# A change to a kernel

A Trainium2 kernel in raw Bass. Each change is traced through the code before it is run; then its result is given, and at the end why.

## The inputs

From the reference program:

~~~python
D_MODEL = 1024
BATCH = 1
SEQ = 512
DEPTH = 2
GRID_W = 64
CTX_LEN = 256
BRANCH_W = D_MODEL // 2
N_BRANCH = 3
M_HEADS = 4
M_DV = BRANCH_W // M_HEADS
M_DQK = M_DV // 2
M_CHUNK = 128
M_INIT = -1e30
POOL_GROUPS = 4
POOL_GC = BRANCH_W // POOL_GROUPS
POOL_WINDOWS = (2, 4, 8, 16)
NA_HEADS = 8
NA_DH = BRANCH_W // NA_HEADS
NA_KH = 8
NA_KW = 16
N_EXPERTS = 16
EXPERT_FF = D_MODEL
EC_FACTOR = 2
ROPE_BASE = 10000.0
RMS_EPS = 1e-6
N_MOD = 6
SPLIT_SIZES = (M_HEADS * M_DQK, M_HEADS * M_DQK, M_HEADS * M_DV, M_HEADS * M_DV, 4 * M_HEADS,
               POOL_GROUPS * POOL_GC, NA_HEADS * NA_DH, NA_HEADS * NA_DH, NA_HEADS * NA_DH,
               N_BRANCH * D_MODEL)
PROJ_W = sum(SPLIT_SIZES)
kernel_name = 'hybrid_mlstm_pool_natten_ecmoe_dit'
_drawn_inputs = setup_inputs
def setup_inputs(seed: int = 0) -> dict:
    key = jax.random.key(seed)
    ks = jax.random.split(key, 20)
    f32 = jnp.float32
    def nrm(k, shape, scale):
        return jax.random.normal(k, shape, f32) * scale
    D = D_MODEL
    lin = jnp.linspace(3.0, 6.0, M_HEADS, dtype=f32)
    gb_base = jnp.zeros((4, M_HEADS), f32).at[1].set(lin).at[3].set(lin)
    return {
        'x': nrm(ks[0], (BATCH, SEQ, D), 1.0),
        'c': nrm(ks[1], (BATCH, D), 1.0),
        'ctx': nrm(ks[2], (BATCH, CTX_LEN, D), 1.0),
        'c_ctx': nrm(ks[3], (D,), 1.0),
        'norm_gain': 1.0 + nrm(ks[4], (DEPTH, 4, D), 0.05),
        'ada_w': nrm(ks[5], (DEPTH, D, N_MOD * D), 0.5 * D ** -0.5),
        'ada_b': nrm(ks[6], (DEPTH, N_MOD * D), 0.02),
        'w_in': nrm(ks[7], (DEPTH, D, PROJ_W), D ** -0.5),
        'mlstm_gate_bias': gb_base[None] + nrm(ks[8], (DEPTH, 4, M_HEADS), 0.1),
        'pool_w': nrm(ks[9], (DEPTH, POOL_GROUPS, POOL_GC, POOL_GC), POOL_GC ** -0.5),
        'pool_scale': 1.0 + nrm(ks[10], (DEPTH, BRANCH_W), 0.1),
        'na_rpb': nrm(ks[11], (DEPTH, NA_HEADS, 2 * NA_KH - 1, 2 * NA_KW - 1), 0.1),
        'w_branch': nrm(ks[12], (DEPTH, N_BRANCH, BRANCH_W, D), BRANCH_W ** -0.5),
        'w_out': nrm(ks[13], (DEPTH, D, D), D ** -0.5),
        'router_w': nrm(ks[14], (DEPTH, D, N_EXPERTS), D ** -0.5),
        'w_gate': nrm(ks[15], (DEPTH, N_EXPERTS, D, EXPERT_FF), D ** -0.5),
        'w_up': nrm(ks[16], (DEPTH, N_EXPERTS, D, EXPERT_FF), D ** -0.5),
        'w_down': nrm(ks[17], (DEPTH, N_EXPERTS, EXPERT_FF, D), EXPERT_FF ** -0.5),
    }
def setup_inputs(seed=0):
    import zlib
    import numpy as np
    out = dict(_drawn_inputs(seed))
    spreads = {}
    factors = {'na_rpb': 3.789}
    for name, (base, spread) in spreads.items():
        noise = np.random.default_rng([zlib.crc32(name.encode()), seed]).standard_normal(out[name].shape)
        drawn = base * np.exp(spread * noise) if base else spread * noise
        out[name] = __import__('jax').numpy.asarray(drawn.astype(out[name].dtype))
    for name, factor in factors.items():
        out[name] = (out[name] * factor).astype(out[name].dtype)
    return out
~~~

## The kernel

This version passes the check below. Parts that the changes do not touch are left out, as marked.

~~~python
import concourse.bass as bass
from concourse import mybir
from contextlib import ExitStack
F32 = mybir.dt.float32
F32R = mybir.dt.float32r
U32 = mybir.dt.uint32
ALU = mybir.AluOpType
ACT = mybir.ActivationFunctionType
AX = mybir.AxisListType
D, S, CTX, DEPTH = 1024, 512, 256, 2
TOK = S + CTX
P = 128
KD = D // P
LT, CT = S // P, CTX // P
NT = LT + CT
# ... lines 16 to 23 left out
NE, FF = 16, 1024
# ... lines 25 to 30 left out
CI, CU, CL, CMF, CMB, CNM, CED, CCOS, CSIN, CSEL = 0, 128, 256, 384, 512, 640, 768, 832, 1088, 1344
# ... lines 32 to 64 left out
def build(nc, A, out):
    ctx = ExitStack()
    with ctx:
# ... lines 68 to 70 left out
        def sem(name):
            if name not in made:
                made[name] = ctx.enter_context(nc.semaphore(name))
            return made[name]
# ... lines 75 to 78 left out
        x_raw = sb("x_sb", NT * D)[:, :]
        x_sb = x_raw.rearrange("p (t d) -> p t d", t=NT)
# ... lines 81 to 84 left out
        zone = sb("zone", ZW)
# ... lines 86 to 119 left out
        ident = cst[:, CI:CI + P]
# ... lines 121 to 139 left out
        held = [x_raw[:, 4096:5120], x_raw[:, 5120:6144], cst[:, 128:1152], small[:, at[0]:at[0] + 1024]]
# ... lines 141 to 207 left out
        grow = cut(zone, 26900, "p (s d) -> p s d", 2048, s=2)
# ... lines 209 to 214 left out
        xn = cut(zone, 12288, "p (t d) -> p t d", 6144, t=NT)
# ... lines 216 to 229 left out
        aexp = cut(zone, 25900, "p (t e) -> p t e", NT * NE, t=NT)
        asum, arec = cut(zone, 26000, None, NT), cut(zone, 26010, None, NT)
        xe = cut(zone, 18432, None, 1024)
        gained_last = [x_raw[:, 4096:5120], x_raw[:, 5120:6144], zone[:, 16384:17408], zone[:, 17408:18432]]
# ... lines 234 to 239 stand in the diff
        xeT = cut(zone, 19456, "p (k c) -> p k c", 768, k=KD)
        gsil = cut(zone, 20224, None, 768)
        hidm = cut(zone, 20992, None, 768)
        hidL = cut(zone, 21760, "p (b g m) -> p b g m", 512, b=4, g=2)
        hidC = cut(zone, 22272, "p (b g m) -> p b g m", 256, b=2, g=4)
        ytm = cut(zone, 22528, None, 768)
# ... lines 246 to 252 stand in the diff
        rooms = [cut(area, o, "p (e k c) -> p e k c", 1024 * n, e=2 * n, k=KD) for area, o, n in ROOMS]
        pidx = cut(zone, 26700, None, 8).bitcast(U32)
        PAIRS_AT = {0: (0, None), 1: (1, 2), 2: (3, 4), 3: (5, 6), 4: (7, None)}
        def pair_ps(p):
# ... lines 257 to 260 left out
        def bank(j):
            return PS[j // 2][:, (j % 2) * 512:(j % 2) * 512 + 512]
        v_dram = [dram(f"v_dram{l}", (S, BW)) for l in range(DEPTH)]
        xn_dram = [dram(f"xn_dram{l}", (TOK, D)) for l in range(DEPTH)]
        x_dram = [dram(f"x_dram{l}", (S, D)) for l in range(DEPTH)]
# ... lines 266 to 286 left out
        moe_base = []
        for l in range(DEPTH):
# ... lines 289 to 302 left out
            moe_base.append(list(filled))
# ... lines 304 to 306 left out
        SPLITS = [(name, half) for name in ("qk", "v", "o", "kn", "qn", "vn", "pu") for half in HALVES.get(name, (0, 1))] \
# ... lines 308 to 316 left out
        def w_ready(s):
            return sem(f"w_ready{s}")
        released = {}
        def n1_dve(l, what, n):
            return 18 * l + {"rstd": n + n // 2 + 1, "xn": n + n // 2 + 2, "scale": 10, "low": 11 + n}[what]
# ... lines 322 to 369 left out
        def _(pe):
            mm, tr = nc.tensor.matmul, nc.tensor.transpose
            def unit(key):
                src, slot, count, _, _ = units[key]
                pe.wait_ge(w_ready(slot), 16 * count)
# ... lines 375 to 410 left out
            for l in range(DEPTH):
# ... lines 412 to 418 left out
                def early_columns(tiles=range(NT)):
                    for t in tiles:
                        if t % 2:
                            pe.wait_ge(sem("n1_dve"), n1_dve(l, "xn", t))
# ... lines 423 to 476 left out
                def gate_sums():
# ... lines 478 to 480 left out
                    mm(b7[:, 144:192], ones[:, :], lf[:, :, 0:24], start=True, stop=True).then_inc(sem("gate_pe"), 1)
                def gate_rows():
                    pe.wait_ge(sem("gate_dve"), gate_dve(l, "ga"))
                    tr(b7[0:64, 192:320], ga.rearrange("p r c -> p (r c)"), ident).then_inc(sem("gate_pe"), 1)
                def maxima_back():
                    pe.wait_ge(sem("gate_dve"), gate_dve(l, "cm"))
                    mm(b7[:, 320:384], amx[0:64, 0:1].to_broadcast([64, P]), ident[0:64, 0:64], start=True, stop=True)
                    tr(b7[:, 384:448], cm, ident[0:64, 0:64]).then_inc(sem("gate_pe"), 1)
                def u_rows():
                    pe.wait_ge(sem("gate_dve"), gate_dve(l, "gexp"))
                    tr(b7[0:64, 192:320], ucol.rearrange("p r c -> p (r c)"), ident).then_inc(sem("gate_pe"), 1)
# ... lines 492 to 812 left out
                def sums(t):
                    pe.wait_ge(sem("lg4"), l * PER["lg4"] + t + 1)
                    mm(bank(7)[:, t * NE:(t + 1) * NE], lg4[t % 2], cst[:, CSEL:CSEL + NE], start=True, stop=True)                        .then_inc(sem("logit"), 1)
# ... lines 816 to 877 left out
                pair = ident[0:2 * NE, 0:2 * NE]
                tr(bank(1)[0:ns, 0:2 * NE], tif[:, 0:ns], pair)
                for x in range(2):
                    for g in range(len(SETS[l])):
                        c = (1 + 2 * x + g) * 2 * NE
                        i = tr(bank(1)[:, c:c + 2 * NE], twide[:, x, g, :], pair)
# ... lines 884 to 888 left out
                def gather_T(e, add_):
                    pe.wait_ge(sem("xe_in"), l * PER["xe_in"] + 16 * e + 16 * (1 + add_))
                    pe.sem_inc(sem("turn"), 1)
                    for k in range(KD):
                        i = tr(PS[0][:, k * 128:k * 128 + ns], rows_of(k), ident[0:ns, 0:ns])
# ... lines 894 to 902 left out
                def in_half(s, gi, rows=None):
# ... lines 904 to 906 left out
                    for k in range(4 * (s % 2), 4 * (s % 2) + 4):
                        for j in range(G):
                            i = mm(bank(((2, 4), (3, 5))[s // 2][gi])[j * M:(j + 1) * M, 0:W], xeT[:, k, c0:c0 + M],
                                   w[k % 4][:, j * W:(j + 1) * W], start=(k == 0), stop=(k == KD - 1))
                    return i
                def unit_in(e, s):
                    held_one = not first and s == 0
                    pe.wait_ge(w_ready(s), e * 16 + 16 * (moe_base[l][s] + (0 if held_one else 1)))
                def out_half(s, gi, at_=None):
                    w = (slot_ap(s) if at_ is None else at_).rearrange("p (k n) -> p k n", k=4)
                    _, _, M, G, _ = SETS[l][gi]
                    W = D // G
                    for k in range(4 * (s % 2), 4 * (s % 2) + 4):
                        for j in range(G):
                            i = mm(bank((3, 5)[gi])[j * M:(j + 1) * M, 0:W],
                                   hidL[:, k % 4, k // 4, :] if gi == 0 else hidC[:, k % 2, k // 2, :],
                                   w[:, k % 4, j * W:(j + 1) * W], start=(k == 0), stop=(k == KD - 1))
                    return i
                def place(e, t):
                    pe.wait_ge(sem("oh_add"), 4 * e + (t + 1))
                    pe.sem_inc(sem("turn"), 1)
                    for j in range(2):
                        i = mm(bank(HOT_BANKS[t % 2][j]), oh[64 * j:64 * j + 64, t * P:(t + 1) * P],
                               ytm[64 * j:64 * j + 64, 0:512], start=True, stop=True)
                    i.then_inc(sem("oh_mm"), 1)
                def pair_T(p):
# ... lines 933 to 936 left out
                    for k in range(KD):
                        i = tr(pair_ps(p)[:, k * P:(k + 1) * P], pairs[p][:, 512 * (k // 4) + k % 4:512 * (k // 4) + 512:4], ident)
                    i.then_inc(sem("xe_T"), 1)
                def expert(e, hot, turns=(None, None)):
                    pe.wait_ge(sem("xeT"), l * PER["xeT"] + e + 1)
                    for s in (0, 2):
                        if s == 2 and hot and turns[0]:
                            pair_T(turns[0])
                        if s == 2:
                            pe.wait_ge(sem("ytm"), l * PER["ytm"] + e + 1)
                            pe.sem_inc(sem("turn"), 1)
                            if hot:
                                pe.wait_ge(sem("oh"), e + 1)
                                pe.sem_inc(sem("turn"), 1)
                        for half in range(2):
                            if hot and s == 2:
                                place(e, half)
                            use_held = not (first or hot) and s + half == 0
# ... lines 955 to 964 left out
                    if hot:
                        place(e, 2)
# ... lines 967 to 969 left out
                    if hot and turns[0]:
                        pe.wait_ge(sem("xp_a"), turns[0] + 1)
                    pe.wait_ge(sem("hid"), l * PER["hid"] + e + 2)
                    for b in range(4):
                        i = tr(bank(6)[:, b * P:(b + 1) * P], hidm[:, b:512:4] if near_rows(l) else hidm[:, b * P:(b + 1) * P], ident)
                    i.then_inc(sem("hid_T"), 1)
                    if hot:
                        place(e, 3)
                    if first:
# ... lines 979 to 981 left out
                        for b in range(2):
                            i = tr(bank(7)[:, b * P:(b + 1) * P], hidm[:, 512 + b * P:512 + (b + 1) * P], ident)
                        i.then_inc(sem("hid_Tc"), 1)
                    pe.wait_ge(sem("hidL"), l * PER["hidL"] + e + 1)
                    pe.sem_inc(sem("turn"), 1)
# ... lines 987 to 993 stand in the diff
                        pe.wait_ge(sem("hidC"), e + 1)
                        pe.sem_inc(sem("turn"), 1)
                        for s in (4, 5):
                            out_half(s, 1).then_inc(sem("unit_done"), 1)
                def last_expert(e):
# ... lines 999 to 1031 stand in the diff
                    for e, turns in PAIRS_AT.items():
                        expert(e, e > 0, turns)
                        if turns[1]:
                            pair_T(turns[1])
                with pe.Fori(0 if first else len(PAIRS_AT), NE if first else NE - 1) as e:
# ... lines 1037 to 1040 left out
        def _(act):
# ... lines 1042 to 1047 left out
            def split(l, h):
                _, slot, count, _, _ = units[(l,) + SPLITS[h]]
                act.wait_ge(w_ready(slot), 16 * count)
                A_(unit_hi(slot, ring_r), unit_lo(slot), ACT.Copy).then_inc(sem("w_hi"), 1)
            def ada_rows(l, g, b):
                act.wait_ge(sem("ada_done"), 12 * l + 4 * g + 4)
                A_(modr[g], bank(b).rearrange("p (u n) -> p u n", u=4), ACT.Copy).then_inc(sem("ada_rows"), 1)
# ... lines 1055 to 1063 left out
            for l in range(DEPTH):
# ... lines 1065 to 1069 left out
                def row_root(t):
                    link(A_(junk, x_sb[:, t, :], ACT.Square, accum_out=ssx[:, t:t + 1]))
                    A_(ssx[:, t:t + 1], ssx[:, t:t + 1], ACT.Sqrt, bias=epsc, scale=1.0 / D).then_inc(sem("n1_ss"), 1)
                def row_scaled(t):
                    act.wait_ge(sem("n1_dve"), n1_dve(l, "rstd", t))
                    A_(xn[:, t, :], x_sb[:, t, :], ACT.Copy, scale=rstd[:, t:t + 1]).then_inc(sem("n1_xn"), 1)
# ... lines 1076 to 1083 left out
                else:
                    A_(amx, epsc, ACT.Sqrt)
                    for t in range(NT + 1):
                        if t < NT:
                            act.wait_ge(sem(f"moe_in{t}"), 16)
                            link(A_(junk, xn[:, t, :], ACT.Square, accum_out=ss[:, t:t + 1]))
# ... lines 1090 to 1099 left out
                for k in range(KD):
# ... lines 1101 to 1105 left out
                    A_(hi_r[:, k, :], PS[N1_PS[l][k]][:, 0:TOK], ACT.Copy).then_inc(sem("h_hi"), 1)
                split(l, 2)
                act.wait_ge(sem("narrow"), l + 1)
                A_(part, PS[3][:, 0:TOK], ACT.Copy).then_inc(sem("part"), 1)
# ... lines 1110 to 1115 left out
                for t in range(NT):
                    act.wait_ge(sem("proj"), l * PER["proj"] + t + 1)
                    if t < nt(l):
                        A_(qk_tm[:, t, 0:256], bank(QK_BANKS[t])[:, 0:256], ACT.Copy, scale=DK ** -0.5)
                    A_(qk_tm[:, t, 256:512], bank(QK_BANKS[t])[:, 256:512], ACT.Copy).then_inc(sem("proj_out"), 1)
# ... lines 1121 to 1134 left out
                def turned(j):
# ... lines 1136 to 1138 left out
                    if c < nt(l):
                        A_(qT[:, :, c * P:(c + 1) * P], b4[:, 0:2, :], ACT.Copy)
                    A_(kT[:, :, c * P:(c + 1) * P], b4[:, 2:4, :], ACT.Copy).then_inc(sem("qkT"), 1)
# ... lines 1142 to 1218 left out
                for f in KN_ORDER[l]:
                    act.wait_ge(sem("np"), l * PER["np"] + g + 1)
                    A_(knT[:, f, :], PS[f][:, 0:TOK], ACT.Copy).then_inc(sem("np_out"), 1)
# ... lines 1222 to 1245 left out
                def rows_B(grp):
# ... lines 1247 to 1249 left out
                    A_(rowB[grp % 2], bank(6 + grp % 2)[:, 256:512], ACT.Copy).then_inc(sem("a_B"), 1)
# ... lines 1251 to 1253 left out
                for t in range(NT):
# ... lines 1255 to 1257 left out
                    A_(vstage[t % 2] if t < LT else vctx[:, t - LT, :], bank(VN_BANKS[t]), ACT.Copy).then_inc(sem("np_out"), 1)
# ... lines 1259 to 1261 left out
                for n in range(len(steps)):
# ... lines 1263 to 1268 left out
                    A_(prT[n % 2][0][:, lo:512], bank(4)[:, lo:512], ACT.Copy).then_inc(sem("a_pT0"), 1)
# ... lines 1270 to 1275 left out
                for n, f in enumerate(POOL_ORDER):
# ... lines 1277 to 1280 left out
                    act.drain().then_inc(sem("pu"), 1)
# ... lines 1282 to 1285 left out
                def branch_hi(b, k):
                    A_(br_hi(b)[:, k, 0:TW(l)], brT[:, b, k, 0:TW(l)], ACT.Copy).then_inc(sem("br_hi"), 1)
                def split_branch(q):
                    act.wait_ge(sem(f"mg_in{q % 2}"), 16 * (6 * l + q // 2 + 1))
                    A_(branch_w(q, True, ring_r), branch_w(q, False), ACT.Copy).then_inc(sem("w_hi"), 1)
# ... lines 1291 to 1293 left out
                for n in range(3 * KD):
# ... lines 1295 to 1309 left out
                    if n in (19, 21):
                        act.wait_ge(sem("x_back"), l * PER["x_back"] + 32)
                        A_(wo_hi(0, n // 21), wo_lo(0, n // 21, False), ACT.Copy).then_inc(sem("br_hi"), 1)
                def wout_hi(h):
                    act.wait_ge(w_ready(1), 16 * units[l, "wout", 1][2])
                    A_(wo_hi(1, h), wo_lo(1, h, False), ACT.Copy).then_inc(sem("br_hi"), 1)
                act.wait_ge(sem("mg_added"), (l + 1) * PER["mg_added"])
                for t in WA_ORDER[:1 + nt(l)]:
                    if t is None:
                        act.wait_ge(sem("end_dve"), end_dve(l, "acc7"))
                        A_(hi_r[:, KD - 1, 0:TW(l)], acc[:, KD - 1, 0:TW(l)], ACT.Copy).then_inc(sem("wa_hi"), 1)
                        wout_hi(0)
                        wout_hi(1)
                    else:
                        A_(hi_r[:, 0:KD - 1, t * P:(t + 1) * P], acc[:, 0:KD - 1, t * P:(t + 1) * P], ACT.Copy)\
                            .then_inc(sem("wa_hi"), 1)
                A_(amx, epsc, ACT.Sqrt)
                def x_half(t):
# ... lines 1328 to 1330 left out
                    A_(xT[t % 2][:, 0:4, :], bank(4).rearrange("p (k t) -> p k t", k=4), ACT.Copy).then_inc(sem("xT_a"), 1)
                def x_scaled(t):
# ... lines 1333 to 1335 left out
                    A_(xst[t % 2], x_sb[:, t, :], ACT.Copy, scale=rstx[:, t:t + 1]).then_inc(sem("xst"), 1)
# ... lines 1337 to 1341 left out
                def x_square(t):
                    act.wait_ge(sem("x_new"), l * PER["x_new"] + t + 1)
                    link(A_(yjunk, x_sb[:, t, :], ACT.Square, accum_out=ssx[:, t:t + 1]))
                    A_(ssx[:, t:t + 1], ssx[:, t:t + 1], ACT.Sqrt, bias=epsc, scale=1.0 / D).then_inc(sem("n2_ss"), 1)
                def quarters(t):
# ... lines 1347 to 1349 left out
                    A_(lg4[t % 2], bank(6)[:, 0:P], ACT.Copy).then_inc(sem("lg4"), 1)
# ... lines 1351 to 1372 left out
                for s in range(len(streams(l))):
                    act.wait_ge(sem("end_pe"), end_pe(l, ("grow0", "grow1")[s]))
                    i = A_(grow[:, s, :], PS[2 + s][:, :], ACT.Copy)
                i.then_inc(sem("end_act"), 1)
                ns = nslot[l]
                act.drain().then_inc(sem("ytm"), 1)
                def act_expert(e, turn=None):
# ... lines 1380 to 1392 left out
                    A_(hidL.rearrange("p b g m -> p (b g m)"), bank(6), ACT.Copy).then_inc(sem("hidL"), 1)
# ... lines 1394 to 1397 left out
                    i = A_(ytm[:, 0:512], bank(3), ACT.Copy, scale=gcur[:, 0:1])
                    if first:
                        i = A_(ytm[:, 512:768], bank(5)[:, 0:256], ACT.Copy, scale=gcur[:, 1:2])
                    i.then_inc(sem("ytm"), 1)
                def pair_in(p):
                    act.wait_ge(sem("xe_T"), l * PER["xe_T"] + 2 + p)
                    A_(*pair_copy(p), ACT.Copy).then_inc(sem("xp_a"), 1)
                if not first:
                    for e, turns in PAIRS_AT.items():
                        act_expert(e, turns[0])
                        if turns[1]:
                            pair_in(turns[1])
                with act.Fori(0 if first else len(PAIRS_AT), NE if first else NE - 1) as e:
# ... lines 1411 to 1429 stand in the diff
                    A_(ssx[:, 1:2], bank(6)[:, 0:1], ACT.Sqrt, bias=epsc, scale=1.0 / D).then_inc(sem("fix_act"), 1)
        @block.vector
        def _(dve):
            V = nc.vector
# ... lines 1434 to 1445 left out
            def in_scale(l, i):
                gcol = pcol[l][:, 16:48].rearrange("p (g k) -> p g k", g=4)
                link(V.tensor_tensor(cA[i], modc[l][:, 24 * i + 8:24 * i + 16, :],
                                     gcol[:, 2 * i, :].unsqueeze(2).to_broadcast([P, 8, 2]), ALU.mult))
            def first_scale(l, b):
# ... lines 1451 to 1455 left out
                link(V.tensor_tensor(cA[0].rearrange("p (q u) s -> p u q s", u=4), src[:, :, 2:4],
                                     gcol[:, 0, :].rearrange("p (q u) -> p u q", u=4).unsqueeze(3).to_broadcast([P, 4, 2, 2]), ALU.mult))
            def out_gain(l, i):
                gcol = pcol[l][:, 16:48].rearrange("p (g k) -> p g k", g=4)
                link(V.tensor_tensor(cG[i], modc[l][:, 24 * i + 16:24 * i + 24, :],
                                     gcol[:, 2 * i + 1, :].unsqueeze(2).to_broadcast([P, 8, 2]), ALU.mult))
            def add_experts(l, t):
                if l == 0:
                    dve.wait_ge(sem(f"moe_in{t}"), 16)
                if t == 0:
                    dve.drain()
                V.tensor_tensor(gained[t % 2], xn[:, t, :], grow[:, t // LT, :], ALU.mult)
                dve.wait_ge(sem("n3_ss"), l * PER["n3_ss"] + t + 1)
                link(V.reciprocal(rstd[:, t:t + 1], ss[:, t:t + 1]))
                V.scalar_tensor_tensor(x_sb[:, t, :], gained[t % 2], rstd[:, t:t + 1], x_sb[:, t, :], ALU.mult, ALU.add)\
# ... lines 1471 to 1482 left out
            for l in range(DEPTH):
# ... lines 1484 to 1492 left out
                def row_scaled(t):
# ... lines 1494 to 1496 left out
                    if t % 2:
                        V.tensor_scalar(xn[:, t, :], x_sb[:, t, :], rstd[:, t:t + 1], None, ALU.mult).then_inc(sem("n1_dve"), 1)
# ... lines 1499 to 1511 left out
                def low_parts(k):
                    dve.wait_ge(sem("h_hi"), l * PER["h_hi"] + k + 1)
                    if k == 0 and not first:
                        dve.wait_ge(sem("x_out"), 16 * LT)
                    V.tensor_tensor(lo_r[:, k, :], PS[N1_PS[l][k]][:, 0:TOK], hi_r[:, k, :].bitcast(F32), ALU.subtract)\
                        .then_inc(sem("n1_dve"), 1)
                for k in range(KD):
                    dve.wait_ge(sem("n1_T"), l * KD + k + 1)
                    V.tensor_scalar(PS[N1_PS[l][k]][:, S:TOK], PS[N1_PS[l][k]][:, S:TOK], cA[0][:, k, 1:2], cS(l, 0)[:, k, 1:2],
                                    ALU.mult, ALU.add).then_inc(sem("n1_colC"), 1)
# ... lines 1522 to 1535 left out
                for r in range(2):
                    i = V.scalar_tensor_tensor(steps4(gt1)[:, r], g4[:, r, :, 4:8], -1.0, g4[:, r, :, 4:8], ALU.mult, ALU.max)
# ... lines 1538 to 1541 left out
                dve.drain()
# ... lines 1543 to 1553 left out
                dve.drain().then_inc(sem("gate_dve"), 1)
# ... lines 1555 to 1560 left out
                dve.drain()
# ... lines 1562 to 1564 left out
                dve.drain()
# ... lines 1566 to 1569 left out
                dve.drain().then_inc(sem("gate_dve"), 1)
# ... lines 1571 to 1652 left out
                def fin(grp):
# ... lines 1654 to 1662 left out
                    V.tensor_tensor(dst, src, mul, ALU.mult).then_inc(sem("a_fin"), 1)
# ... lines 1664 to 1712 left out
                dve.drain()
                for n, gi in enumerate(POOL_ORDER):
# ... lines 1715 to 1726 left out
                    dve.drain()
# ... lines 1728 to 1743 left out
                for n in range(3 * KD):
# ... lines 1745 to 1751 left out
                    V.tensor_tensor(dst[:, 0:TW(l)], sg[f % 2][:, 0:TW(l)], PS[(f % 2) * 2][:, 0:TW(l)],
                                    ALU.mult).then_inc(sem("mg_free"), 1)
# ... lines 1754 to 1828 left out
                for j in range(8):
# ... lines 1830 to 1833 left out
                    if j % 4 == 3:
                        V.max_index(ti[:, o8:o8 + 8], tv[:, o8:o8 + 8], affT)
                        dve.drain()
# ... lines 1837 to 1845 left out
                for g, (s, c0, M, G, _) in enumerate(SETS[l]):
                    wv = twide.rearrange("p x g (j m) -> p x g j m", m=M)
                    V.tensor_copy(wv[:, 0, g], top_v[:, 0:M].unsqueeze(1).to_broadcast([2 * NE, G, M]))
                    for j in range(G):
                        i = V.tensor_scalar(wv[:, 1, g, j], tif[:, 0:M], float(G) if first else 1.0,
                                            float(j) if first else 0.0, ALU.mult, ALU.add)
# ... lines 1852 to 1866 left out
                else:
# ... lines 1868 to 1871 left out
                    dve.drain().then_inc(sem("icur"), 1)
                    V.tensor_copy(gval[:, 0, :], bank(1)[:, 32:48])
                    V.tensor_copy(idxf, bank(1)[:, 96:112]).then_inc(sem("icur"), 1)
                    dve.drain()
                    for j in range(2):
                        i = V.tensor_scalar(lrow_f[64 * j:64 * j + 64, :], idxf[64 * j:64 * j + 64, NE - 1:NE], 2.0, float(j), ALU.mult, ALU.add)
# ... lines 1878 to 1880 left out
                def modulate(ps):
                    for s, c0, cw in [(0, 0, 64)] + ([(1, 64, 32)] if first else []):
                        V.tensor_tensor(xeT[:, :, c0:c0 + cw], ps[:, :, c0:c0 + cw],
                                        eA[:, :, s:s + 1].to_broadcast([P, KD, cw]), ALU.mult)
                    dve.drain()
# ... lines 1886 to 1889 left out
                dve.drain().then_inc(sem("hid"), 1)
                if first:
                    dve.drain().then_inc(sem("hid_c"), 1)
# ... lines 1893 to 1899 left out
                def placed(e, t):
                    dve.wait_ge(sem("oh_mm"), 4 * e + (t + 1) - 4)
                    for j in range(2):
                        i = V.tensor_tensor(xn[:, t, 512 * j:512 * j + 512], xn[:, t, 512 * j:512 * j + 512],
                                            bank(HOT_BANKS[t % 2][j]), ALU.add)
                    i.then_inc(sem("oh_add"), 1)
                if not first:
                    dve.drain().then_inc(sem("oh"), 1)
                    dve.drain().then_inc(sem("oh_add"), 6)
                    dve.wait_ge(sem("fills_in"), 16 * NT + 16)
                def expert(e, col, hot, ps, ready=None):
# ... lines 1911 to 1916 left out
                    else:
                        dve.wait_ge(sem("ytm"), l * PER["ytm"] + e + 1)
                        V.tensor_copy(gcur[:, 0:1], gval[:, 0, col]).then_inc(sem("iprev"), 1)
                        if hot:
# ... lines 1921 to 1927 left out
                    V.tensor_tensor(hidm[:, 0:512], gsil[:, 0:512], bank(3), ALU.mult).then_inc(sem("hid"), 1)
                    if first:
                        dve.wait_ge(sem("unit_done"), 6 * e + 4)
                        dve.wait_ge(sem("gsil_c"), e + 1)
                        V.tensor_tensor(hidm[:, 512:768], gsil[:, 512:768], bank(5)[:, 0:256], ALU.mult)\
# ... lines 1933 to 1937 left out
                    else:
                        if hot:
                            placed(e, 2)
                            placed(e, 3)
                        V.tensor_copy(idx1, idxf[:, col])
                        dve.drain()
                        V.tensor_scalar(oh, iota, idx1, None, ALU.is_equal).then_inc(sem("oh"), 1)
# ... lines 1945 to 1949 left out
                if first:
                    with dve.Fori(0, NE) as e:
                        expert(e, bass.ds(e, 1), False, turned_ps)
                else:
                    expert(0, slice(0, 1), False, rooms[0][:, 0], 1)
                    dve.wait_ge(sem("unit_done"), l * PER["unit_done"] + 6)
                    V.memset(xn[:, 0:LT, :], 0.0)
                    dve.drain()
                    at_e = 0
                    for room, (_, _, n) in zip(rooms, ROOMS):
                        end_e = min(at_e + 2 * n, NE - 1)
                        with dve.Fori(max(at_e, 1), end_e) as e:
                            expert(e, bass.ds(e, 1), True, room[:, bass.ds(e - at_e, 1)].rearrange("p o k c -> p (o k) c"),
                                   len(pairs) if at_e else e)
                        at_e = end_e
# ... lines 1965 to 1997 stand in the diff
                    link(V.reciprocal(rstd[:, LT:LT + 1], ssx[:, 1:2]))
                    dve.wait_ge(sem("xe_in"), l * PER["xe_in"] + 32)
                    V.scalar_tensor_tensor(x15, g15, rstd[:, LT:LT + 1], x15, ALU.mult, ALU.add).then_inc(sem("fix_dve"), 1)
        @block.gpsimd
        def _(pool):
            G = nc.gpsimd
            def split(l, h, parts=1):
                slot = units[(l,) + SPLITS[h]][1]
                if h < 2:
                    pool.wait_ge(w_ready(slot), 16 * units[(l,) + SPLITS[h]][2])
# ... lines 2008 to 2017 left out
            for l in range(DEPTH):
                first = l == 0
                if not first:
                    pool.wait_ge(sem("n1_dve"), n1_dve(l, "xn", NT - 1))
# ... lines 2022 to 2031 left out
                def weighted(n):
# ... lines 2033 to 2035 left out
                    G.tensor_tensor(vws[n % 2], v_ext[:, (FW, BWD)[r][st]], xp1[:, r, 4 * st:4 * st + 4].unsqueeze(2)
                                    .to_broadcast([P, MH, 129]), ALU.mult).then_inc(sem("m_vw"), 1)
# ... lines 2038 to 2120 left out
                if not first:
# ... lines 2122 to 2130 left out
                    pool.wait_ge(sem("x_out"), 16 * LT * 2)
                    G.indirect_dma_start(x15, None, half_rows(x_dram[0]),
                                         bass.IndirectOffsetOnAxis(ap=lrow[:, 0:1], axis=0)).then_inc(sem("xe_in"), 16)
                    pool.wait_ge(sem("fix_dve"), 3)
                    pool.wait_ge(sem("x_out"), 16 * LT * 3)
# ... lines 2136 to 2139 left out
                pool.drain().then_inc(sem("ig_free"), 1)
# ... lines 2141 to 2161 left out
        def _(sp):
            last = [None] * 6
            def load(key):
# ... lines 2165 to 2169 left out
                sp.dma_start(dst.rearrange("p (k n) -> p k n", k=nk), src).then_inc(w_ready(slot), 16)
                last[slot] = released[key]
            for l in range(DEPTH):
# ... lines 2173 to 2199 left out
                for key in [k_ for k_ in units if k_[0] == l and k_[1] not in ("bg", "wout") and not early(k_)]:
# ... lines 2201 to 2206 left out
                    if key == (0, "ada", 0, 0):
                        sp.dma_start(x_sb[:, 0:LT, :], A["x"][0].rearrange("(t p) d -> p t d", p=P)).then_inc(sem("x_in"), 16)
                        sp.dma_start(x_sb[:, LT:NT, :], A["ctx"][0].rearrange("(t p) d -> p t d", p=P)).then_inc(sem("x_in"), 16)
# ... lines 2210 to 2239 left out
                for s, t0, t1 in [(0, 0, LT), (1, LT, NT)][:len(streams(l))]:
                    src = (A["x"][0], A["ctx"][0])[s] if l == 0 else x_dram[l]
                    sp.dma_start(x_sb[:, t0:t1, :], src.rearrange("(t p) d -> p t d", p=P)).then_inc(sem("x_back"), 16)
                def rows_src(src):
                    return src.rearrange("o (p k) n -> p (o k) n", p=P) if near_rows(l) else src.rearrange("o (k p) n -> p (o k) n", p=P)
                if l > 0:
                    rows = rows_src(A["w_gate"][l][0:1, 0:512, :])
                    sp.dma_start(x_raw[:, 4096:6144].rearrange("p (k n) -> p k n", k=2), rows[:, 0:2, :]).then_inc(sem("early_in"), 16)
# ... lines 2248 to 2255 left out
                def expert_unit(e, s, at_=None):
                    w, c = exp_src[s]
                    src = w[l][bass.ds(e, 1), c:c + 512, :]
                    if near_rows(l):
                        sp.dma_start(slot_ap(s) if at_ is None else at_, src.rearrange("o (p k) n -> p (o k n)", p=P)).then_inc(w_ready(s), 16)
                    else:
                        sp.dma_start(slot_ap(s).rearrange("p (k n) -> p k n", k=4),
                                     src.rearrange("o (k p) n -> p (o k) n", p=P)).then_inc(w_ready(s), 16)
                def keep_x(t):
                    sp.wait_ge(sem("x_new"), l * PER["x_new"] + t + 1)
                    sp.dma_start(x_dram[0][t * P:(t + 1) * P, :], x_sb[:, t, :]).then_inc(sem("x_out"), 16)
# ... lines 2267 to 2269 left out
                for s in range(6):
                    if s < 3:
                        sp.wait_ge(sem(last[s][0]), last[s][1])
                    elif s == 4 and l > 0:
                        keep_x(LT - 1)
# ... lines 2275 to 2286 stand in the diff
                            sp.wait_ge(sem(f"xn_out{x}"), l * PER["xn_out"] + 8 * nt(l))
                        sp.wait_ge(sem("logit"), l * PER["logit"] + nt(l))
                        if l == 0:
                            sp.wait_ge(sem("xe_in"), 16)
                    if s in (0, 2):
                        w, e = exp_src[s][0], (l if s == 0 else 0)
                        sp.dma_start(slot_ap(s)[:, 0:2048].rearrange("p (k n) -> p k n", k=2),
                                     rows_src(w[l][e:e + 1, 0:512, :])[:, 0:2, :]).then_inc(w_ready(s), 16)
                    else:
                        expert_unit(0, s)
                if near_rows(l):
                    sp.dma_start(iota, A["iota"]).then_inc(sem("fills_in"), 16)
                def refill(e, n=6, s0=0):
                    for s in range(s0, n):
                        sp.wait_ge(sem("unit_done"), l * PER["unit_done"] + 6 * e + (s - 5))
# ... lines 2302 to 2316 stand in the diff
                    for j in range(3):
                        load((l + 1, "ada", l + 1, j))
                if l == 0:
                    for t in range(nt(l)):
                        if t % LT == 0:
                            sp.wait_ge(sem(("y_lat", "y_ctx")[t // LT]), 16 * NE)
                        sp.dma_start(xn[:, t, :], moe_dram[t // LT][t % LT * P:(t % LT + 1) * P, :]).then_inc(sem(f"moe_in{t}"), 16)
                if l + 1 < DEPTH:
# ... lines 2325 to 2328 left out
                    for t in range(LT):
                        sp.wait_ge(sem("x_tile"), l * PER["x_tile"] + t + 1)
                        sp.dma_start(x_dram[l + 1][t * P:(t + 1) * P, :], x_sb[:, t, :]).then_inc(sem("x_out"), 16)
            for t in range(LT):
                sp.wait_ge(sem("x_tile"), (DEPTH - 1) * PER["x_tile"] + t + 1)
                sp.dma_start(out[0, t * P:(t + 1) * P, :], x_sb[:, t, :]).then_inc(sem("x_out"), 16)
            sp.wait_ge(sem("x_out"), 16 * LT * 3)
# ... lines 2336 to 2338 left out
def kernel(**inputs):
# ... lines 2340 to 2349 left out
    arrays["iota"] = np.tile(np.arange(S, dtype=np.float32)[None], (P, 1))
# ... lines 2351 to 2356 left out
~~~

## The check

Each version is built for the chip and then run in the instruction-level simulator with its race detector on. The run must end, and the outputs must be finite and agree with the reference within bounds. A version can fail by a data race, a semaphore race, a deadlock, NaN or inf, wrong values, a read of memory that it has not written, or a refusal by the build. The simulator fills memory that was never written with NaN and refuses most reads of bytes that still belong to an earlier tile.

## Change 1, to the kernel above

~~~diff
--- before.py
+++ after.py
@@ -234,6 +234,7 @@
         lrow = cut(zone, 26710, None, 1).bitcast(U32)
         lrow_f = cut(zone, 26712, None, 1)
         x15, sum15, y15, g15, grow15 = [cut(zone, 29744 + 512 * i, None, 512) for i in range(5)]
+        oh15 = y15
         both_halves = cut(zone, 32304, None, P)
         ohT = cut(zone, 32432, "p (t m) -> p t m", 4 * 64, t=LT)
         gained = [cut(zone, 19456 + 1024 * i, None, 1024) for i in range(2)]
@@ -246,7 +247,7 @@
         oh = cut(zone, 23296, None, S)
         iota = cut(zone, 28976, None, S)
         idxf, idx1 = cut(zone, 26620, None, NE), cut(zone, 26640, None, 1)
-        FIRST_DOWN = {4: x_raw[:, 0:4096], 5: zone[:, 12288:16384]}
+        FIRST_DOWN = {5: zone[:, 12288:16384]}
         HOT_BANKS = ((4, 5), (0, 1))
         ROOMS = ((zone, 29744, 3), (zone, 23808, 2), (zone, 16384, 2), (zone, 27928, 1))
         pairs = [area[:, o + 1024 * i:o + 1024 * i + 1024] for area, o, n in ROOMS for i in range(n)]
@@ -987,7 +988,7 @@
                     for s in (4, 5):
                         pe.wait_ge(w_ready(s), e * 16 + 16 * (moe_base[l][s] + 1))
                         pe.sem_inc(sem("turn"), 1)
-                        i = out_half(s, 0, None if first or hot else FIRST_DOWN[s])
+                        i = out_half(s, 0, None if first or hot else FIRST_DOWN.get(s))
                         if not first:
                             i.then_inc(sem("unit_done"), 1)
                     if first:
@@ -999,33 +1000,35 @@
                     pe.wait_ge(sem("xeT"), l * PER["xeT"] + e + 1)
                     pe.wait_ge(sem("ytm"), l * PER["ytm"] + e + 1)
                     pe.wait_ge(sem("oh"), e + 1)
+                    def sum_rows(t):
+                        if t == 0:
+                            pe.wait_ge(sem("fix_act"), 1)
+                        pe.wait_ge(sem("oh_add"), 4 * e + 3 + t)
+                        for j in range(2):
+                            i = mm(bank(7)[64 * j:64 * j + 64, :], ohT[:, t, :], xn[:, t, 512 * j:512 * j + 512],
+                                   start=(t == 0), stop=(t == LT - 1))
+                        return i
                     for s in range(4):
-                        if s < 2:
-                            place(e, 2 * s)
-                            place(e, 2 * s + 1)
-                        if s == 3:
-                            pe.wait_ge(sem("oh"), e + 2)
+                        place(e, s)
+                        if s == 1:
+                            pe.wait_ge(sem("fix_dve"), 1)
                             for t in range(LT):
-                                i = tr(bank(7)[:, 64 * t:64 * t + 64], oh[0:64, t * P:(t + 1) * P], ident[0:64, 0:64])
+                                i = tr(bank(6)[:, 64 * t:64 * t + 64], oh15[0:64, t * P:(t + 1) * P], ident[0:64, 0:64])
                             i.then_inc(sem("fix_pe"), 1)
+                        if s > 1:
+                            sum_rows(s - 2)
                         unit_in(e, s)
                         in_half(s, 0).then_inc(sem("unit_done"), 1)
-                    pe.wait_ge(sem("fix_act"), 1)
-                    pe.wait_ge(sem("oh_add"), 4 * e + 6)
-                    for t in range(LT):
-                        for j in range(2):
-                            i = mm(bank(4)[64 * j:64 * j + 64, :], ohT[:, t, :], xn[:, t, 512 * j:512 * j + 512],
-                                   start=(t == 0), stop=(t == LT - 1))
-                    i.then_inc(sem("fix_pe"), 1)
+                    sum_rows(2)
                     pe.wait_ge(sem("hid"), l * PER["hid"] + e + 2)
                     for b in range(4):
                         i = tr(bank(6)[:, b * P:(b + 1) * P], hidm[:, b:512:4], ident)
                     i.then_inc(sem("hid_T"), 1)
+                    sum_rows(3).then_inc(sem("fix_pe"), 1)
                     pe.wait_ge(sem("hidL"), l * PER["hidL"] + e + 1)
                     for s in (4, 5):
                         pe.wait_ge(w_ready(s), e * 16 + 16 * (moe_base[l][s] + 1))
                         out_half(s, 0).then_inc(sem("unit_done"), 1)
-                    pe.wait_ge(sem("fix_dve"), 1)
                     pe.wait_ge(sem("fix_act"), 3)
                     mm(bank(6)[:, 0:1], both_halves, ssx[:, 0:1], start=True, stop=True).then_inc(sem("fix_pe"), 1)
                 if not first:
@@ -1411,19 +1414,23 @@
                     act_expert(e)
                 if not first:
                     e = NE - 1
-                    for t in range(LT):
+                    def sum_square(t):
                         act.wait_ge(sem("oh_add"), 4 * e + 3 + t)
                         link(A_(junk, xn[:, t, :], ACT.Square, accum_out=ss[:, t:t + 1]))
+                    act.wait_ge(sem("fix_pe"), 1)
+                    A_(ohT.rearrange("p t m -> p (t m)"), bank(6)[:, 0:256], ACT.Copy).then_inc(sem("fix_act"), 1)
+                    sum_square(0)
+                    sum_square(1)
                     act.wait_ge(sem("unit_done"), l * PER["unit_done"] + 6 * e + 2)
                     act.wait_ge(sem("hid"), l * PER["hid"] + e + 1)
                     A_(gsil[:, 0:512], bank(2), ACT.Silu).then_inc(sem("gsil"), 1)
+                    sum_square(2)
+                    sum_square(3)
                     A_(ss[:, 0:LT], ss[:, 0:LT], ACT.Sqrt, bias=epsc, scale=1.0 / D).then_inc(sem("n3_ss"), 1)
-                    act.wait_ge(sem("fix_pe"), 1)
-                    A_(ohT.rearrange("p t m -> p (t m)"), bank(7)[:, 0:256], ACT.Copy).then_inc(sem("fix_act"), 1)
                     act.wait_ge(sem("hid_T"), l * PER["hid_T"] + e + 1)
                     A_(hidL.rearrange("p b g m -> p (b g m)"), bank(6), ACT.Copy).then_inc(sem("hidL"), 1)
                     act.wait_ge(sem("fix_pe"), 2)
-                    A_(sum15, bank(4), ACT.Copy).then_inc(sem("fix_act"), 1)
+                    A_(sum15, bank(7), ACT.Copy).then_inc(sem("fix_act"), 1)
                     act.wait_ge(sem("fix_dve"), 2)
                     A_(junk[:, 0:512], y15, ACT.Square, accum_out=ssx[:, 0:1]).then_inc(sem("fix_act"), 1)
                     act.wait_ge(sem("fix_pe"), 3)
@@ -1965,33 +1972,33 @@
                     e = NE - 1
                     dve.wait_ge(sem("ytm"), l * PER["ytm"] + e + 1)
                     V.tensor_copy(gcur[:, 0:1], gval[:, 0, e:e + 1])
+                    V.tensor_copy(idx1, idxf[:, e:e + 1])
+                    dve.drain()
+                    V.tensor_scalar(oh15, iota, idx1, None, ALU.is_equal).then_inc(sem("fix_dve"), 1)
                     for t in range(LT):
                         placed(e, t)
-                    V.tensor_copy(idx1, idxf[:, e:e + 1])
-                    dve.drain()
-                    V.tensor_scalar(oh, iota, idx1, None, ALU.is_equal).then_inc(sem("oh"), 1)
-                    for j in range(2):
-                        V.tensor_copy(grow15[64 * j:64 * j + 64, :], grow[64 * j:64 * j + 64, 0, 512 * j:512 * j + 512])
-                        V.tensor_copy(both_halves[64 * j:64 * j + 64, 64 * (1 - j):64 * (1 - j) + 64], ident[64 * j:64 * j + 64, 64 * j:64 * j + 64])
-                        i = V.tensor_copy(both_halves[64 * j:64 * j + 64, 64 * j:64 * j + 64], ident[64 * j:64 * j + 64, 64 * j:64 * j + 64])
-                    i.then_inc(sem("fix_dve"), 1)
-                    for t in range(LT):
-                        V.tensor_tensor(gained_last[t], xn[:, t, :], grow[:, 0, :], ALU.mult)
+                        if t == 0:
+                            for j in range(2):
+                                V.tensor_copy(grow15[64 * j:64 * j + 64, :], grow[64 * j:64 * j + 64, 0, 512 * j:512 * j + 512])
+                                V.tensor_copy(both_halves[64 * j:64 * j + 64, 64 * (1 - j):64 * (1 - j) + 64], ident[64 * j:64 * j + 64, 64 * j:64 * j + 64])
+                                V.tensor_copy(both_halves[64 * j:64 * j + 64, 64 * j:64 * j + 64], ident[64 * j:64 * j + 64, 64 * j:64 * j + 64])
+                        if t < LT - 1:
+                            dve.wait_ge(sem("oh_add"), 4 * e + 3 + t)
+                            V.tensor_tensor(gained_last[t], xn[:, t, :], grow[:, 0, :], ALU.mult)
                     dve.wait_ge(sem("unit_done"), l * PER["unit_done"] + 6 * e + 4)
                     dve.wait_ge(sem("gsil"), l * PER["gsil"] + e + 1)
                     V.tensor_tensor(hidm[:, 0:512], gsil[:, 0:512], bank(3), ALU.mult).then_inc(sem("hid"), 1)
+                    V.tensor_tensor(gained_last[LT - 1], xn[:, LT - 1, :], grow[:, 0, :], ALU.mult)
                     dve.wait_ge(sem("n3_ss"), l * PER["n3_ss"] + 1)
                     link(V.reciprocal(rstd[:, 0:LT], ss[:, 0:LT]))
                     def x_last(t):
-                        dve.wait_ge(sem(f"moe_in{t}"), 32)
                         V.scalar_tensor_tensor(x_sb[:, t, :], gained_last[t], rstd[:, t:t + 1], x_sb[:, t, :], ALU.mult, ALU.add)\
                             .then_inc(sem("x_tile"), 1)
-                    for t in range(LT - 1):
+                    for t in range(LT):
                         x_last(t)
                     dve.wait_ge(sem("unit_done"), l * PER["unit_done"] + 6 * e + 6)
                     dve.wait_ge(sem("fix_act"), 2)
                     V.scalar_tensor_tensor(y15, bank(3), gcur[:, 0:1], sum15, ALU.mult, ALU.add).then_inc(sem("fix_dve"), 1)
-                    x_last(LT - 1)
                     dve.wait_ge(sem("fix_dve"), 2)
                     V.tensor_tensor(g15, y15, grow15, ALU.mult)
                     dve.wait_ge(sem("fix_act"), 4)
@@ -2275,12 +2282,10 @@
                         for x in range(2):
                             sp.wait_ge(sem(f"xn_out{x}"), l * PER["xn_out"] + 8 * nt(l))
                         sp.wait_ge(sem("logit"), l * PER["logit"] + nt(l))
+                        expert_unit(0, 4)
                         expert_unit(0, 5, FIRST_DOWN[5])
-                        sp.wait_ge(sem("x_out"), 16 * LT * 2)
-                        expert_unit(0, 4, FIRST_DOWN[4])
-                        for x in (5, 4):
-                            sp.wait_ge(w_ready(x), 16 * (moe_base[l][x] + 1))
-                            expert_unit(1, x)
+                        sp.wait_ge(w_ready(5), 16 * (moe_base[l][5] + 1))
+                        expert_unit(1, 5)
                         break
                     elif s == 4:
                         for x in range(2):
@@ -2302,15 +2307,9 @@
                         sp.sem_inc(sem("turn"), 1)
                         expert_unit(e, s)
                 if l > 0:
-                    refill(1, 4, 1)
-                with sp.Fori(1 if l == 0 else 2, NE if l == 0 else NE - 1) as e:
+                    refill(1, 5, 1)
+                with sp.Fori(1 if l == 0 else 2, NE) as e:
                     refill(e)
-                if l > 0:
-                    refill(NE - 1, 5)
-                    for t in range(LT):
-                        if t == 2:
-                            refill(NE - 1, 6, 5)
-                        sp.dma_start(x_sb[:, t, :], x_dram[0][t * P:(t + 1) * P, :]).then_inc(sem(f"moe_in{t}"), 16)
                 for s in range(6):
                     last[s] = ("unit_done", l * PER["unit_done"] + 6 * NE - 5 + s)
                 if l + 1 < DEPTH:
~~~

### Trace

1. The hunks in order.
 - Names: `oh15 = y15`, zone 30768..31280.
 - `FIRST_DOWN` loses key 4, which was `x_raw[:, 0:4096]`.
 - `expert` uses `FIRST_DOWN.get(s)`.
 - PE `last_expert`: one-hot transposes move to bank 6, row sums to bank 7, split into `sum_rows(0..3)`. The late `fix_dve` 1 wait and the `oh` e+2 wait go.
 - ACT: the `ohT` copy from bank 6 comes first, the squares are split around `gsil`, and `sum15` is read from bank 7.
 - DVE: `oh15` is built first with `fix_dve`; the copies and `gained_last` interleave with `placed`; `x_last` loses the `moe_in{t}` 32 wait.
 - SP: expert 0 slot 4 loads into its own slot, the `x_out` 128 wait and the prefetch of expert 1 slot 4 go, `refill(1, 5, 1)` replaces `refill(1, 4, 1)`, the loop runs to `NE`, and the reload of `x_sb` from `x_dram[0]` goes.

2. Is `oh15` in free bytes? Room 0 is zone 29744..32816 and is read by DVE in its own earlier passes, `expert` 0 to 5. `x15` is 29744..30256, `sum15` 30256..30768, `y15` 30768..31280, `g15` to 31792, `grow15` to 32304, then `both_halves` to 32432 and `ohT` to 32688. These do not overlap. `y15` is overwritten only after `unit_done` 6e+6, and PE issues that after the transposes of `oh15`; matmuls complete in program order. No clash.

3. Bank 6 in the last expert. PE writes columns 0..255 and increments `fix_pe` to 1. ACT reads, then `fix_act` becomes 1. `sum_rows(0)` waits for `fix_act` 1 before PE reaches the `hidm` transposes into bank 6. Expert 14's read of bank 6 precedes `hidL`, which PE waited for in `expert`. The final `mm(bank(6)[:, 0:1]...)` waits for `fix_act` 3, after ACT's `hidL` copy. Ordered throughout.

4. Bank 7. The j halves write partitions 0..63 and 64..127, which are different quadrants, so the two `start=(t == 0)` clears do not touch each other, by the Trainium skill's PSUM page. Between `sum_rows` calls PE writes banks 0, 1, 2, 3, 4, 5 and 6, never 7. ACT reads bank 7 after `fix_pe` 2, issued on `sum_rows(3)`. Clean.

5. Counts on `oh_add`. The seed is 6, and experts 1 to 15 add four each, so after `placed(15, t)` the value is 6+56+t+1 = 63+t = 4e+3+t. `sum_rows(t)`, `sum_square(t)` and the DVE wait all use that number. `place(15, 2)` needs 63, which is `placed(15, 0)`. The hot banks (4,5) and (0,1) therefore alternate behind their readers.

6. Could the new order deadlock? DVE makes `oh15` after `ytm`, so `fix_dve` 1 does not depend on `last_expert`. PE does `place` 0 and 1, transposes, and ACT answers with `fix_act` 1. PE's `sum_rows(0)` needs `placed(0)`; DVE needs only `place(0)`. ACT's `gsil` needs `unit_done` 6e+2 and `hid` e+1. DVE's `hidm` needs `unit_done` 6e+4 and `gsil`. PE's `sum_rows(2)` needs `placed(2)`, done before `hidm`. ACT's `hid_T` wait precedes `fix_pe` 2, matching PE's order. The chain ends.

7. Does `both_halves` lose its guard? `fix_dve` 1 now fires before those copies. PE's product waits for `fix_act` 3; ACT issues that after `fix_dve` 2, on DVE's `y15`, which follows the copies in DVE's FIFO and several later waits. The same chain covers `grow15`.

8. Slot 4 counts. Expert 0 waits for `moe_base+1`, met by `expert_unit(0, 4)`. Expert 1 waits for one load more, from `refill(1, 5, 1)` at s=4, which waits for `unit_done` 6-1 = 5, the end of expert 0's slot 4 product. For e=2, s=0 the wait is 7; for e=15, s=5 it is 90. The loop to `NE` covers what the removed tail did. `w_ready(5)` is waited on before its second load. Slot 4's bytes lie in left-out lines; the removed `x_out` wait ordered reads of `x_sb` there.

9. Removed waits and `x_sb`. Previously SP did `sp.wait_ge(sem("x_out"), 16 * LT * 2)`, overwrote `x_raw[:, 0:4096]`, reloaded it, and DVE waited for `moe_in{t}` 32. Now DVE updates the original `x_sb` in place. The values should still be there, since no printed line of the expert phase writes x_raw 0..4095.

10. But `keep_x(t)` is a DMA that reads `x_sb[:, t, :]` into `x_dram[0]` and increments `x_out`. What orders its read before the write `V.scalar_tensor_tensor(x_sb[:, t, :], ...)` in `x_last`? DVE's only printed wait on `x_out` is 16*LT = 64 in `low_parts`, which covers the layer 0 stores. SP's 128 wait is gone.

11. Could the order come through Pool? Pool waits for `x_out` 128, gathers `x15`, and increments `xe_in`. DVE waits for `xe_in` +32 only near the end, after all four `x_last` writes. ACT and PE show no `x_out` wait. Not through Pool.

12. Through later DMAs on SP? DVE waits for `fills_in` 16*NT+16, including `iota`, issued after `keep_x`. The DMA page says completion is not FIFO per issuing engine. It also says a semaphore write lands after earlier writes of the same SDMA engine, so 128-partition transfers over all 16 engines could be ordered on silicon. It nevertheless tells authors to rely on the DMA's own completion semaphore, and a detector following semaphores sees no edge. The real transfer is long finished, so values should not suffer.

13. A side effect: the final output stores also increment `x_out`, and SP no longer holds them behind 128. Pool's 128 wait could formally be met by them. They follow `x_last`, so the conflict on `x_sb` is met earlier.

14. Weighing: banks, counts, slots and ordering of the last expert close. The open fault is the unordered pair, the DMA read in `keep_x` against the DVE write in `x_last`. It hinges on the detector not crediting queue order, and left-out DVE lines might hold a wait. The forecast is a data race, with a pass as the main alternative.

Verdict before the run: it fails with a data race (chance of passing: 39 in 100).

### Result

The version failed with a data race.

~~~text
RaceCondition: Single-core race (core 0)
READ(zone) without proper synchronization with prior op WRITE(zone) which is DVE instruction #1371, but this READ is only synchronized with DVE instructions through #1369.
Prior Instruction I-13119 : DVE TensorTensor wait:S[oh_mm]>=60 out=[dt.float32@zone_set+15360:[[32816, 128], [1, 512]]] in=[dt.float32@zone_set+15360:[[32816, 128], [1, 512]], dt.float32@ps0_set:[[1024, 128], [1, 512]]] op=AluOpType.add 
Current Instruction I-13124 : DVE TensorTensor out=[dt.float32@zone_set+17408:[[32816, 128], [1, 1024]]] in=[dt.float32@zone_set+15360:[[32816, 128], [1, 1024]], dt.float32@zone_set+26900:[[32816, 128], [1, 1024]]] op=AluOpType.mult 
~~~

## Trying a fix

The prior write is `placed(15, 3)`, half 0: zone 15360 is tile 3 of `xn`, and `oh_mm` 60 is 4*15 + 4 - 4. The read is `V.tensor_tensor(gained_last[LT - 1], ...)`, whose output is zone 17408. The change set a DVE wait on `oh_add` before tiles 0 to 2 only (`if t < LT - 1`) and moved tile 3 past `hidm` without one. Earlier waits cover DVE only through #1369, not #1371. The repair needs `oh_add` 4e+3+LT-1 = 66 directly before that read, leaving `hidm` early. The same kind of slip is step 10's: `x_last` overwrites `x_sb` with no wait for the `keep_x` reads. A DVE wait for `x_out` 128 before `x_last` supplies it, without restoring the reload.

~~~diff
--- before.py
+++ after.py
@@ -1989,7 +1989,9 @@
                     dve.wait_ge(sem("gsil"), l * PER["gsil"] + e + 1)
                     V.tensor_tensor(hidm[:, 0:512], gsil[:, 0:512], bank(3), ALU.mult).then_inc(sem("hid"), 1)
+                    dve.wait_ge(sem("oh_add"), 4 * e + 3 + LT - 1)
                     V.tensor_tensor(gained_last[LT - 1], xn[:, LT - 1, :], grow[:, 0, :], ALU.mult)
                     dve.wait_ge(sem("n3_ss"), l * PER["n3_ss"] + 1)
                     link(V.reciprocal(rstd[:, 0:LT], ss[:, 0:LT]))
+                    dve.wait_ge(sem("x_out"), 16 * LT * 2)
                     def x_last(t):
                         V.scalar_tensor_tensor(x_sb[:, t, :], gained_last[t], rstd[:, t:t + 1], x_sb[:, t, :], ALU.mult, ALU.add)\
~~~

The seed 6 plus 60 increments makes 66, all issued before the new wait, so it ends and orders both halves of tile 3. The four layer 0 stores and four `keep_x` stores make 128 without needing `x_last`. The output stores follow `x_tile`, hence the DVE wait, so Pool's wait for 128 also stays unambiguous. The main risk is a further unordered pair that the first stop hid, likely involving slot 4 or a left-out line. Chance of passing: 83 in 100.

The patched version passed the check.

The pass confirms that the missing wait for `oh_add` 66 was the fault reported; the patched version was not run on a chip. That line cures it and keeps the early `hidm`. The `x_out` wait was not tested alone, and no run reported a race on `x_sb`. It likely adds more order than needed, so "The same kind of slip is step 10's" above is not shown. "Four `keep_x` stores" rests on left-out lines, since only `keep_x(LT - 1)` is printed as a call.

## Why change 1 failed

A read after a write on one engine needs its own ordering. The Trainium skill's Vector engine page says that program order does not make such a read safe, but one intervening DVE op removed the stale read it measured. The `hidm` product stands between, so a chip is probably unharmed. Before the change, a `dve.drain()` stood between the last `placed` and the `gained_last` loop. The waits for `gsil` and `unit_done` bring only `oh_add` 64.

The trace in hindsight. The right outcome came by a wrong cause. The trace blamed `keep_x` against `x_last`. The run stopped on another pair, and the patched version adds a wait for `x_out` there, so no printed run decides that doubt.

Step 5 is false where it says "`sum_rows(t)`, `sum_square(t)` and the DVE wait all use that number": the DVE wait covers t = 0 to 2, and tile 3 has none.

Step 14 is false where it says "ordering of the last expert close"; that read was open.

Step 4 is false in detail: "PE writes banks 0, 1, 2, 3, 4, 5 and 6". Between the first and last `sum_rows` the writes outside bank 7 go to banks 0, 1, 3 and 6; bank 7 is still safe.

Step 12's "sees no edge" was a guess about the detector. Within one ring a later packet's write comes after an earlier packet's read, so `iota`, issued after `keep_x` and waited for by DVE through `fills_in`, likely orders that pair. Step 13's doubt is met in the patched version, because the output stores follow DVE's wait for `x_out` 128. Step 8 rested on left-out slot addresses.

To carry over. When work moves on one engine past a drain or out of a guarded loop, list for each moved read the last write of the same bytes on that engine and find the drain, or the wait, direct or through another engine, that covers it, including the trip that the loop's guard skips.
